# A change to a kernel

A Trainium2 kernel in Tile. Each change is traced through the code before it is run; then its result is given, and at the end why.

## The inputs

From the reference program:

~~~python
D_MODEL = 1024
BATCH = 1
SEQ = 1024
DEPTH = 2
N_MIXERS = 2
RMS_EPS = 1e-6
ROPE_THETA = 10000.0
Q_BLOCK = 128
MAX_POS_OFFSET = 4096
DA_HEADS = 8
DA_QK_DIM = 64
DA_V_DIM = 2 * DA_QK_DIM
DA_WIDTH = DA_HEADS * DA_V_DIM
MLA_HEADS = 8
MLA_Q_LORA = 384
MLA_KV_LORA = 256
MLA_NOPE = 128
MLA_ROPE = 64
MLA_V = 128
MLA_WIDTH = MLA_HEADS * MLA_V
MLA_IN = MLA_Q_LORA + MLA_KV_LORA + MLA_ROPE + MLA_WIDTH
DEPTH_2 = 1
HEAD_DIM = 64
A_GROUPS = 4
A_WIDTH = A_GROUPS * HEAD_DIM
CHUNK = 128
B_HEADS = 6
B_WIDTH = B_HEADS * HEAD_DIM
DIL_PAIRS = ((128, 1), (512, 4), (2048, 16))
C_HEADS_PER_GROUP = 2
C_GROUPS = len(DIL_PAIRS)
C_HEADS = C_GROUPS * C_HEADS_PER_GROUP
C_WIDTH = C_HEADS * HEAD_DIM
C_DILATIONS = tuple(d for (w, d) in DIL_PAIRS for _ in range(C_HEADS_PER_GROUP))
N_OFFSETS = DIL_PAIRS[0][0] // DIL_PAIRS[0][1] + 1
MIX_WIDTH = A_WIDTH + B_WIDTH + C_WIDTH
IN_WIDTH = 2 * A_WIDTH + 3 * B_WIDTH + 3 * C_WIDTH
D_FF = 2816
CONV_WIDTH = 3
EPS = 1e-6
def setup_inputs(seed=0):
    out = dict(first_inputs(seed))
    for name, value in second_inputs(seed + 1).items():
        if name != "x":
            out[name + "_2"] = value
    return out
def setup_inputs(seed=0):
    import zlib
    import numpy as np
    out = dict(_drawn_inputs(seed))
    spreads = {}
    factors = {'norm_g0': 5.215,
     'lam_q1': 125.824,
     'lam_k1': 64.0,
     'lam_q2': 8.0,
     'lam_k2': 8.0,
     'subln_g': 5.964,
     'ada_b1': 4.129,
     'norm_g1': 8.0,
     'q_a_norm_g': 8.0,
     'kv_a_norm_g': 8.0,
     'g_sgu_2': 5.542,
     'conv_b_2': 4.265,
     'b_sp_2': 2.851}
    for name, (base, spread) in spreads.items():
        noise = np.random.default_rng([zlib.crc32(name.encode()), seed]).standard_normal(out[name].shape)
        drawn = base * np.exp(spread * noise) if base else spread * noise
        out[name] = __import__('jax').numpy.asarray(drawn.astype(out[name].dtype))
    for name, factor in factors.items():
        out[name] = (out[name] * factor).astype(out[name].dtype)
    return out
~~~

## The kernel

This version passes the check below. Parts that the changes do not touch are left out, as marked.

~~~python
import math
from contextlib import ExitStack
from itertools import chain
import concourse.bass as bass
import concourse.tile as tile
from concourse import mybir
from concourse.masks import make_identity
F32 = mybir.dt.float32
F32R = mybir.dt.float32r
I32 = mybir.dt.int32
AF = mybir.ActivationFunctionType
ALU = mybir.AluOpType
AX = mybir.AxisListType.X
PSUM = bass.MemoryType.PSUM
DRAM = bass.MemoryType.DRAM
S = 1024
D = 1024
EPS = 1e-6
BIG = 1e30
ZMAX = 41.0
HP_A = HP_M = HP_C = HP_B = 0
LEAD = 0
ROPE_INV = [10000.0 ** (-i / 32.0) for i in range(32)]
SBUF_TAGS = {
    "h4": (4096, 16),
    "kk": (4096, 4),
    "qq": (4096, 4),
    "ab": (4096, 2),
    "pt": (8192, 4),
    "e": (4096, 3),
    "v": (8192, 1),
    "z": (4096, 2),
    "wr": (2048, 2),
    "wh": (4096, 2),
    "wl": (4096, 2),
    "tb": (4096, 2),
    "t2": (2048, 3),
    "tf": (2048, 3),
}
def alternate(a, b):
    for _ in a:
        next(b, None)
        yield
    yield from b
def drain(g):
    for _ in g:
        pass
def ahead(tc, gen, offset):
    if not offset:
        yield from gen
        return
    while True:
        with tc.high_priority(offset):
            x = next(gen, drain)
        if x is drain:
            return
        yield x
def merge(main, fill):
    for _ in range(LEAD):
        next(fill, None)
    for _ in main:
        next(fill, None)
    drain(fill)
def pace(main, total, early, fill, n):
    w = done = 0
    for x in main:
        w += x or 1
        if next(early, 0) == 0:
            while done < n * w / total:
                next(fill, None)
                done += 1
    drain(early)
    drain(fill)
class Net:
    def __init__(self, ctx, tc, a, stop=None):
        self.tc, self.nc, self.a, self.stop = tc, tc.nc, a, stop
        self.pools = {
            t: ctx.enter_context(tc.tile_pool(name=f"p_{t}", bufs=n)) for t, (_, n) in SBUF_TAGS.items()
        }
        self.cst = ctx.enter_context(tc.tile_pool(name="cst", bufs=1))
        self.sm = ctx.enter_context(tc.tile_pool(name="sm", bufs=4))
        self.ps_s = ctx.enter_context(tc.tile_pool(name="ps_s", bufs=2, space=PSUM))
        self.ps_m = ctx.enter_context(tc.tile_pool(name="ps_m", bufs=2, space=PSUM))
        self.dr = ctx.enter_context(tc.tile_pool(name="dr", bufs=1, space=DRAM))
        self.n = 0
        self.mod = {}
    def t(self, tag, shape, dt=F32):
        self.n += 1
        return self.pools[tag].tile(shape, dt, tag=tag, name=f"{tag}_{self.n}")
    def pm(self, shape=(128, 512), tag="m"):
        self.n += 1
        return self.ps_m.tile(list(shape), F32, tag=tag, name=f"{tag}_{self.n}")
    def pS(self, shape=(128, 1024)):
        self.n += 1
        return self.ps_s.tile(list(shape), F32, tag="s", name=f"s_{self.n}")
    def c(self, shape, name, dt=F32):
        return self.cst.tile(shape, dt, tag=name, name=name)
    def small(self, cols, tag):
        self.n += 1
        bufs = {"nm": 3, "sum": 4, "lse": 2, "ld": 1, "al": 2, "ss": 1}[tag]
        return self.sm.tile([128, cols], F32, tag=tag, name=f"{tag}_{self.n}", bufs=bufs)
    def scratch(self, shape, name):
        return self.dr.tile(shape, F32, tag=name, name=name)
    def lo(self, lo, src, hi, eng=None):
        (eng or self.nc.vector).tensor_sub(lo, src, hi.bitcast(F32))
    def wblock(self, src, k, m, lo_eng=None):
        return self.wload([src], k, m, lo_eng)
    def wload(self, srcs, k, m, lo_eng=None):
# ... lines 109 to 112 left out
        for k0 in range(0, k, step):
            n = min(step, k - k0)
            raw = self.t("wr", [128, n, m])
            for i, src in enumerate(srcs):
                nc.sync.dma_start(
                    raw[:, :, i * mm:(i + 1) * mm],
                    src[k0 * 128:(k0 + n) * 128].rearrange("(k p) m -> p k m", p=128))
            h = hi[:, k0:k0 + n]
            nc.scalar.copy(h, raw)
            self.lo(lo[:, k0:k0 + n], raw, h, lo_eng or nc.gpsimd)
        return [(hi[:, i], lo[:, i]) for i in range(k)]
    def mm3(self, out, ws, rs, start=True, stop=True):
        n, last = 0, 3 * len(ws) - 1
        for (wh, wl), (rh, rl) in zip(ws, rs):
            for l, r in ((wh, rh), (wh, rl), (wl, rh)):
                self.nc.tensor.matmul(out, l, r, start=start and n == 0, stop=stop and n == last)
                n += 1
    def setup(self):
        nc, a = self.nc, self.a
        eye = self.t("t2", [128, 128])
        make_identity(nc, eye)
        self.ident_r = self.c([128, 128], "ident_r", F32R)
        nc.scalar.copy(self.ident_r, eye)
        self.ident = self.ident_r.bitcast(F32)
        self.ones1 = self.c([128, 1], "ones_f")
        nc.vector.memset(self.ones1, 1.0)
        self.ones_r = self.c([128, 128], "ones_r", F32R)
        nc.vector.tensor_copy(self.ones_r, self.ones1.to_broadcast([128, 128]))
        self.eps = self.c([128, 1], "eps")
        nc.vector.memset(self.eps, EPS)
        self.halfpi = self.c([128, 1], "halfpi")
        nc.vector.memset(self.halfpi, math.pi / 2)
        self.inv = self.c([128, 1], "inv4")
        self.col = {}
    def columns(self, tile_name, width, names):
        nc, a = self.nc, self.a
        rows = self.t("t2", [128, 128])
        off = 0
        where = {}
        for nme in names:
            if nme.startswith("conv_w"):
                ap = a["conv_w_2"][0, int(nme[-1])]
            else:
                ap = a[nme]
                if len(ap.shape) == 2:
                    ap = ap[0]
            ap = ap.rearrange("(j p) -> j p", p=128)
            j = ap.shape[0]
            nc.sync.dma_start(rows[off:off + j], ap)
            where[nme] = (off, j)
            off += j
        ps = self.pm((128, 128))
        nc.tensor.transpose(ps[:, 0:off], rows[0:off], self.ident[0:off, 0:off])
        cols = self.c([128, width], tile_name)
        nc.vector.tensor_copy(cols[:, 0:off], ps[:, 0:off])
        for nme, (o, j) in where.items():
            self.col[nme] = cols[:, o:o + j]
    def mask_tile(self, name, op, pattern, mult):
        nc = self.nc
        m = self.t("t2", [128, 128])
        nc.gpsimd.memset(m, 0.0)
        nc.gpsimd.affine_select(m, m, pattern, op, -BIG, base=0, channel_multiplier=mult)
        out = self.c([128, 128], name, F32R)
        nc.scalar.copy(out, m)
        return out
    def rope_tables(self, nme):
        nc, a = self.nc, self.a
        inv = self.inv
        two_pi = 2 * math.pi
        c1 = 6.28125
        r1 = two_pi - c1
        c2 = float(int(r1 * 2 ** 20)) / 2 ** 20
        c3 = two_pi - c1 - c2
        magic = 12582912.0
        lim = 3.1415925
        pi = self.t("e", [128, S], I32)
        nc.sync.dma_start(pi, a[nme].to_broadcast([128, S]))
        ang = self.t("e", [128, S])
        nc.vector.tensor_copy(ang, pi)
        nc.vector.tensor_scalar_mul(ang, ang, inv[:, 0:1])
        k = pi.bitcast(F32)
        nc.vector.tensor_scalar_mul(k, ang, 1.0 / two_pi)
        nc.vector.tensor_scalar_add(k, k, magic)
        nc.vector.tensor_scalar_sub(k, k, magic)
        for cc in (c1, c2, c3):
            nc.vector.scalar_tensor_tensor(ang, k, -cc, ang, ALU.mult, ALU.add)
        nc.vector.tensor_scalar(ang, ang, lim, -lim, ALU.min, ALU.max)
        cos, sin = self.t("tb", [128, S]), self.t("tb", [128, S])
        nc.scalar.activation(k, ang, AF.Abs)
        nc.scalar.activation(cos, k, AF.Sin, bias=self.halfpi, scale=-1.0)
        nc.scalar.activation(sin, ang, AF.Sin)
        self.tabs = (cos, sin)
        self.tc.keep_in_program_order(nc.scalar.preload_act_table_set("natural_log_exp_and_others"))
    def sigmoid(self, sg, z, src):
        nc = self.nc
        nc.scalar.activation(sg, src, AF.Abs)
        nc.scalar.activation(sg, sg, AF.Exp, scale=-1.0)
        nc.scalar.activation(sg, sg, AF.Ln, bias=1.0)
        nc.vector.scalar_tensor_tensor(sg, z, 0.0, sg, ALU.min, ALU.subtract)
        nc.scalar.activation(sg, sg, AF.Exp)
    def silu_small(self, src, n, name):
        nc = self.nc
        out = self.c([128, n], name)
        t = self.small(n, "ss")
        self.sigmoid(t, src, src)
        nc.vector.tensor_mul(out, src, t)
        return out
    def modulation(self, cs, w, bcol, names, tags):
        nc = self.nc
        for g, nme in names:
            acc = self.t(tags[0], [128, 1024])
            for k in range(8):
                wt = self.t(tags[1], [128, 1024])
                nc.sync.dma_start(wt, w[k * 128:(k + 1) * 128, g * 1024:(g + 1) * 1024])
                if k == 0:
                    nc.vector.tensor_scalar_mul(acc, wt, cs[:, 0:1])
                else:
                    nc.vector.scalar_tensor_tensor(acc, wt, cs[:, k:k + 1], acc, ALU.mult, ALU.add)
                yield
            out = self.c([128, 8], nme)
            for i in range(2):
                ps = self.pm((128, 4, 128))
                for j in range(4):
                    b = 4 * i + j
                    nc.tensor.transpose(ps[:, j], acc[:, b * 128:(b + 1) * 128], self.ident)
                nc.vector.reduce_sum(out[:, 4 * i:4 * i + 4], ps, axis=AX)
            nc.vector.tensor_add(out, out, bcol[:, g * 8:(g + 1) * 8])
            self.mod[nme] = out
            yield
    def scale_col(self, g, scale, name):
        out = self.c([128, g.shape[1]], name)
        self.nc.vector.scalar_tensor_tensor(out, scale, 1.0, g, ALU.add, ALU.mult)
        return out
    def stat_acc(self, acc, x, gcol=None, first=False, eng=None):
        nc = self.nc
        if first:
            nc.scalar.activation(acc, x, AF.Square, scale=1.0 if gcol is None else gcol)
            return
        sq = self.t("tf", [128, 512])
        nc.scalar.activation(sq, x, AF.Square, scale=1.0 if gcol is None else gcol)
        (eng or nc.gpsimd).tensor_add(acc, acc, sq)
    def stat_sum(self, acc):
        nc = self.nc
        hi = self.t("t2", [128, 512], F32R)
        nc.scalar.copy(hi, acc)
        lo = self.t("tf", [128, 512], F32R)
        self.lo(lo, acc, hi)
        ps = self.pm()
        nc.tensor.matmul(ps, self.ones_r, hi, start=True, stop=False)
        nc.tensor.matmul(ps, self.ones_r, lo, start=False, stop=True)
        return ps
    def rsqrt_mean(self, out, sums, dim):
        nc = self.nc
        nc.scalar.activation(out, sums, AF.Ln, scale=1.0 / dim, bias=self.eps)
        nc.scalar.activation(out, out, AF.Exp, scale=-0.5)
        return out
    def stat_end(self, acc, dim):
        return self.rsqrt_mean(acc, self.stat_sum(acc), dim)
    def new_xt(self, tags):
        n = 8 // len(tags)
        tiles = [self.t(tag, [128, n, 512]) for tag in tags]
        return tiles, [t[:, i] for t in tiles for i in range(n)]
    def move_xt(self, xs, half, tiles, store):
        n = 8 // len(tiles)
        for g, t in enumerate(tiles):
            ap = xs[g * n * 128:(g + 1) * n * 128, half * 512:(half + 1) * 512].rearrange("(c p) t -> p c t", p=128)
            if store:
                self.nc.sync.dma_start(ap, t)
            else:
                self.nc.sync.dma_start(t, ap)
    def make_h(self, xt, rr, acol, bcol, scaled=None):
        nc = self.nc
        out = []
        for c in range(8):
            if scaled is None:
                t = self.t("tf", [128, 512])
                nc.vector.scalar_tensor_tensor(t, xt[c], acol[:, c:c + 1], rr, ALU.mult, ALU.mult)
            else:
                t = scaled[c]
            h = self.t("h4", [128, 2, 512], F32R)
            nc.scalar.activation(h[:, 0], t, AF.Identity, bias=bcol[:, c:c + 1])
            nc.vector.scalar_tensor_tensor(h[:, 1], t, bcol[:, c:c + 1], h[:, 0].bitcast(F32), ALU.add, ALU.subtract)
            out.append((h[:, 0], h[:, 1]))
        return out
    def load_x(self):
        nc, a = self.nc, self.a
        toks = []
        for i in range(8):
            tk = self.t(("kk", "qq")[i // 4], [128, 1024])
            nc.sync.dma_start(tk, a["x"][0, i * 128:(i + 1) * 128, :])
            toks.append(tk)
            if i == 0:
                nc.sync.dma_start(self.inv, a["inv4"])
                self.columns("cols_a", 88, ["c", "ada_b0", "norm_g0", "subln_g", "norm_g1", "ada_b1", "q_a_norm_g",
                                            "kv_a_norm_g", "c_2"])
        return toks
    def turn_x(self, toks, half):
        nc = self.nc
        tiles, xt = self.new_xt(("pt", "pt"))
        for c in range(8):
            ps = self.pm((128, 4, 128), "mf"[c % 2])
            for i in range(4):
                nc.tensor.transpose(ps[:, i], toks[half * 4 + i][:, c * 128:(c + 1) * 128], self.ident)
            nc.scalar.copy(xt[c], ps.rearrange("p a b -> p (a b)"))
        acc = self.t("t2", [128, 512])
        for c in range(8):
            self.stat_acc(acc, xt[c], first=c == 0)
        return tiles, xt, self.stat_end(acc, D)
    def proj(self, ws, hts, half, rows=128):
        ps = self.pm(tag="f")
        self.mm3(ps[0:rows], ws, hts[half])
        return ps
# ... lines 325 to 329 left out
        t1, t2 = self.t("tf", [128, 512]), self.t("tf", [128, 512])
# ... lines 331 to 395 left out
    def move(self, dst, src):
        self.nc.sync.dma_start(dst.bitcast(F32), src.bitcast(F32))
    def score(self, ps, q, j, kk, ks, stop=True):
        nc = self.nc
        nc.tensor.matmul(ps, q(0, j), kk[:, ks], start=True, stop=False)
        nc.tensor.matmul(ps, q(1, j), kk[:, ks], start=False, stop=stop)
    def v_tiles(self, w, cols, k, rs, perm=1, pair=False):
# ... lines 403 to 413 left out
        for half in range(2):
# ... lines 415 to 421 left out
            for i in range(4):
                nc.tensor.transpose(ps[:, i], src[:, i * 128:i * 128 + 128], self.ident)
            ks = slice(4 * half, 4 * half + 4)
            if pair:
# ... lines 426 to 434 left out
    def silu_block(self, w, cols, hts, box):
# ... lines 436 to 439 left out
        for half in range(2):
            zh = z[:, half * 512:half * 512 + 512]
            ps = self.proj(ws, hts, half)
            sg = self.t("tf", [128, 512])
            nc.scalar.copy(zh, ps)
            self.sigmoid(sg, zh, ps)
            nc.gpsimd.tensor_mul(zh, zh, sg)
            yield
    def exp_row(self, ps, scale):
        nc = self.nc
        nm = self.small(1, "nm")
        nc.vector.reduce_max(nm, ps, axis=AX, negate=True)
        nc.vector.tensor_scalar_mul(nm, nm, scale)
        e = self.t("e", [128, S])
        sm = self.small(1, "sum")
        nc.scalar.activation(e, ps, AF.Exp, bias=nm, scale=scale, accum_out=sm)
        nc.vector.reciprocal(sm, sm)
        return e, sm
    def pt_new(self, n=4):
        return [self.t("pt", [128, 4, 512], F32R) for _ in range(n)]
    def pt_fill(self, pts, p, slot, ktiles):
        nc = self.nc
        qs = slice(slot * 128, slot * 128 + 128)
        for g in range((ktiles + 3) // 4):
            n = min(4, ktiles - 4 * g)
            ps = self.pm((128, 4, 128))
            for i in range(n):
                kt = 4 * g + i
                nc.tensor.transpose(ps[:, i], p[:, kt * 128:(kt + 1) * 128], self.ident)
            hi, lo = pts[2 * g][:, 0:n, qs], pts[2 * g + 1][:, 0:n, qs]
            nc.scalar.copy(hi, ps[:, 0:n])
            self.lo(lo, ps[:, 0:n], hi)
    def pv(self, v, pts):
        ps = self.pm()
        self.mm3(ps, [(v[:, 0, k], v[:, 1, k]) for k in range(8)],
                 [(pts[2 * (k // 4)][:, k % 4], pts[2 * (k // 4) + 1][:, k % 4]) for k in range(8)])
        return ps
    def out_proj(self, w, ots, gcol, xs_in, xs_out, half, tags, stats, accs, box):
        nc = self.nc
        tiles, xt = self.new_xt(tags)
        box += [tiles, xt]
        self.move_xt(xs_in, half, tiles, False)
        for n in range(8):
            ws = self.wblock(w[:, n * 128:(n + 1) * 128], 8, 128)
            ps = self.pm(tag="f")
            self.mm3(ps, ws, ots)
            nc.vector.scalar_tensor_tensor(xt[n], ps, gcol[:, n:n + 1], xt[n], ALU.mult, ALU.add)
            for acc, gc in zip(accs, stats):
                self.stat_acc(acc, xt[n], None if gc is None else gc[:, n:n + 1], first=n == 0, eng=nc.vector)
            yield
        if xs_out is not None:
            self.move_xt(xs_out, half, tiles, True)
    def keep_o(self, o):
        t = self.t("h4", [128, 2, 512], F32R)
        self.nc.scalar.copy(t[:, 0], o)
        self.lo(t[:, 1], o, t[:, 0])
        return t[:, 0], t[:, 1]
    def put_o(self, o, od, c, half, ots):
        if ots is None:
            self.nc.sync.dma_start(od[c, :, half * 512:half * 512 + 512], o)
        else:
            ots[half][c] = self.keep_o(o)
    def load_o(self, od, half, cs, ots, fac=None):
        nc = self.nc
        sl = slice(half * 512, half * 512 + 512)
        for c in cs:
            raw = self.t("tf", [128, 512])
            nc.sync.dma_start(raw, od[c, :, sl])
            if fac is not None and c >= 5:
                fc = self.t("tf", [128, 512])
                g = c - 5
                for e in range(2):
                    nc.sync.dma_start(
                        fc[64 * e:64 * e + 64], fac[2 * g + e:2 * g + e + 1, sl].to_broadcast([64, 512]))
                nc.vector.tensor_mul(raw, raw, fc)
            ots[c] = self.keep_o(raw)
            if c % 2:
                yield
    def last_head(self, att, w0, w1, early, loads, proj):
        w = done = 0
        for x in att:
            w += x or 1
            if w <= w0:
                if next(early, drain) is drain:
                    next(loads, None)
                    next(loads, None)
            else:
                drain(early)
                drain(loads)
                while done * w1 < 8 * (w - w0):
                    next(proj, None)
                    done += 1
        drain(proj)
    def da_attention(self, h, kk, q, box, od, ots=None):
        nc = self.nc
        def end(o, half):
            nc.vector.tensor_mul(o, o, box[1][:, half * 512:half * 512 + 512])
            self.put_o(o, od, h, half, ots)
        for half in range(2):
            pts = self.pt_new()
            for slot in range(4):
                es = []
                for s in range(2):
                    ps = self.pS()
                    for kh in range(2):
                        ks = slice(kh * 512, kh * 512 + 512)
                        self.score(ps[:, ks], q[s], half * 4 + slot, kk[s], ks)
                    es.append(self.exp_row(ps, 0.125))
                (e0, r0), (e1, r1) = es
                nc.gpsimd.tensor_scalar(e1, e1, r1, self.neglam, ALU.mult, ALU.mult)
                nc.vector.scalar_tensor_tensor(e0, e0, r0, e1, ALU.mult, ALU.add)
                self.pt_fill(pts, e0, slot, 8)
                yield
            if half and ots is None:
                end(o, 0)
            ps = self.pv(box[0], pts)
            acc = self.t("t2", [128, 512])
            self.stat_acc(acc, ps, first=True)
            o = self.t("t2", [128, 512])
            nc.scalar.activation(o, ps, AF.Copy, scale=self.subg)
            rr = self.stat_end(acc, 128)
            nc.vector.tensor_mul(o, o, rr)
            if half or ots is not None:
                end(o, half)
    def lambdas(self):
        nc, a = self.nc, self.a
        lam = []
        for i in (1, 2):
            ta, tb = self.t("t2", [128, 64]), self.t("t2", [128, 64])
            nc.sync.dma_start(ta, a[f"lam_q{i}"].rearrange("(o n) -> o n", o=1).to_broadcast([128, 64]))
            nc.sync.dma_start(tb, a[f"lam_k{i}"].rearrange("(o n) -> o n", o=1).to_broadcast([128, 64]))
            nc.vector.tensor_mul(ta, ta, tb)
            l = self.c([128, 1], f"lam{i}")
            nc.vector.reduce_sum(l, ta, axis=AX)
            nc.scalar.activation(l, l, AF.Exp)
            lam.append(l)
        lam_init = 0.8 - 0.6 * math.exp(0.0)
        self.neglam = self.c([128, 1], "neglam")
        nc.vector.tensor_sub(self.neglam, lam[1], lam[0])
        nc.vector.tensor_scalar_add(self.neglam, self.neglam, -lam_init)
        self.subg = self.c([128, 1], "subg")
        nc.vector.tensor_scalar_mul(self.subg, self.col["subln_g"], 1.0 - lam_init)
    def layer0(self):
        nc, a = self.nc, self.a
        toks = self.load_x()
        cs = self.silu_small(self.col["c"], 8, "c_act")
        self.rope_tables("positions")
        mods = lambda *names: self.modulation(cs, a["ada_w0"], self.col["ada_b0"], names, ("h4", "h4"))
        tiles0, xt0, rr0 = self.turn_x(toks, 0)
        drain(mods((1, "scale0")))
        acol = self.scale_col(self.col["norm_g0"], self.mod["scale0"], "acol0")
        tiles1, xt1, rr1 = self.turn_x(toks, 1)
        space = [self.t("z", [128, 2, 512]), self.t("z", [128, 2, 512]), self.t("v", [128, 4, 512])]
        scaled = [t[:, i] for t in space for i in range(t.shape[1])]
        for c in range(8):
            nc.vector.scalar_tensor_tensor(scaled[c], xt0[c], acol[:, c:c + 1], rr0, ALU.mult, ALU.mult)
        drain(mods((0, "shift0")))
        shift = self.mod["shift0"]
        hts = [self.make_h(xt0, rr0, acol, shift, scaled), self.make_h(xt1, rr1, acol, shift)]
        xs0 = self.scratch([D, S], "xs0")
        for half, tiles in enumerate((tiles0, tiles1)):
            self.move_xt(xs0, half, tiles, True)
        if self.stop == "h0":
            return self.dump_h(hts)
        od = self.scratch([8, 128, S], "od0")
        w = a["w_in0"]
        def qk(h, box):
            box.append((yield from self.qk_rope(w, h * 128, 1024 + h * 128, hts)))
        def v(h, box):
            box.append((yield from self.v_tiles(w, 2048 + h * 128, 8, hts)))
        def z(h, box):
            yield from self.silu_block(w, 3072 + h * 128, hts, box)
        box = []
        drain(qk(0, box))
        self.lambdas()
        self.columns("cols_b", 56, ["b_ada_2", "final_norm_g"])
        self.columns("cols_c", 62, ["g_mix_2", "g_ffn_2", "g_sgu_2", "conv_b_2"])
        late = [(a["ada_w0"], "ada_b0", 2, "gate0")] + [
            (a["ada_w1"], "ada_b1", g, n) for g, n in ((1, "scale1"), (0, "shift1"), (2, "gate1"))]
        for h in range(7):
            (kq,), box, b2 = box, [], []
            fill = chain(v(h, b2), qk(h + 1, box), z(h, b2))
            if h < 4:
                wa, ba, g, nme = late[h]
                fill = chain(fill, self.modulation(cs, wa, self.col[ba], [(g, nme)], ("ab", "ab")))
            merge(ahead(self.tc, self.da_attention(h, *kq, b2, od), HP_A), fill)
        (kq,), b2 = box, []
        self.xs1 = self.scratch([D, S], "xs1")
        ots = [[None] * 8, [None] * 8]
        acc = self.t("z", [128, 2, 512])
        xbox = [[], []]
        proj = [
            self.out_proj(a["w_out0"], ots[half], self.mod["gate0"], xs0, self.xs1, half, tags, [None], [acc[:, half]],
                          xbox[half])
            for half, tags in enumerate((("kk", "kk", "ab", "ab"), ("pt", "pt")))]
        self.last_head(
            self.da_attention(7, *kq, b2, od, ots), 4, 4, chain(v(7, b2), z(7, b2)),
            self.load_o(od, 0, range(7), ots[0]), proj[0])
        drain(self.load_o(od, 1, range(7), ots[1]))
        acol = self.scale_col(self.col["norm_g1"], self.mod["scale1"], "acol1")
        res = []
        for half in range(2):
            drain(proj[half])
            res.append(self.make_h(xbox[half][1], self.stat_end(acc[:, half], D), acol, self.mod["shift1"]))
        return res
    def lora_norm(self, w, c0, n, dim, gcol, hts, tags):
        nc = self.nc
        accs = [self.t("t2", [128, 512]) for _ in range(2)]
        raws = []
        for b in range(n):
            ws = self.wblock(w[:, c0 + b * 128:c0 + (b + 1) * 128], 8, 128)
            raw = self.t("e", [128, S])
            for half in range(2):
                ps = self.proj(ws, hts, half)
                r = raw[:, half * 512:half * 512 + 512]
                nc.vector.tensor_copy(r, ps)
                self.stat_acc(accs[half], r, first=b == 0)
            raws.append(raw)
        rrs = [self.stat_end(acc, dim) for acc in accs]
        out = [[], []]
        for b in range(n):
            for half in range(2):
                x = self.t("tf", [128, 512])
                nc.vector.scalar_tensor_tensor(
                    x, raws[b][:, half * 512:half * 512 + 512], gcol[:, b:b + 1], rrs[half], ALU.mult, ALU.mult)
                t = self.t(tags[(2 * b + half) % len(tags)], [128, 2, 512], F32R)
                nc.scalar.copy(t[:, 0], x)
                self.lo(t[:, 1], x, t[:, 0])
                out[half].append((t[:, 0], t[:, 1]))
        return out
    def mla_kpe(self, w, c0, hts, kd):
        nc = self.nc
        ws = self.wload([w[:, c0:c0 + 64]] * 2, 8, 128)
        kpe = self.t("e", [128, S], F32R)
        for half in range(2):
            sl = slice(half * 512, half * 512 + 512)
            ps = self.proj(ws, hts, half)
            t = self.t("tf", [128, 512])
            nc.scalar.copy(t, ps)
            sw = self.t("tf", [128, 512])
            for r in range(4):
                o = r ^ 1
                nc.sync.dma_start(sw[32 * r:32 * r + 32], t[32 * o:32 * o + 32])
            nc.vector.tensor_mul(t, t, self.tabs[0][:, sl])
            nc.vector.scalar_tensor_tensor(sw, sw, self.sgn, self.tabs[1][:, sl], ALU.mult, ALU.mult)
            nc.vector.tensor_add(t, t, sw)
            hi = self.t("tf", [128, 512], F32R)
            nc.scalar.copy(hi, t)
            nc.scalar.copy(kpe[0:64, sl], hi[0:64].bitcast(F32))
# ... lines 689 to 691 left out
    def mla_qpe(self, wq, qa, qpe):
        nc = self.nc
        for g in range(2):
            ws = []
            for k in range(3):
                raw = self.t("wr", [128, 4, 64])
                src = wq[k * 128:(k + 1) * 128, g * 768:(g + 1) * 768].rearrange("p (h m) -> p h m", h=4)
                nc.sync.dma_start(raw, src[:, :, 128:192])
                if k == 0:
                    hi, lo = self.t("wh", [128, 3, 2, 128], F32R), self.t("wl", [128, 3, 2, 128], F32R)
                src = raw.rearrange("p h (i f) -> p i h f", i=2)
                h, l = (x[:, k].rearrange("p i (h f) -> p i h f", h=4) for x in (hi, lo))
                nc.scalar.copy(h, src)
                self.lo(l, src, h, nc.gpsimd)
                ws.append((hi[:, k], lo[:, k]))
            ab = [self.t("pt", [128, 2, S], F32R) for _ in range(2)]
            for half in range(2):
                sl = slice(half * 512, half * 512 + 512)
# ... lines 710 to 715 left out
    def split_psum(self, ps, dst):
        self.nc.scalar.copy(dst[:, 0], ps)
        self.lo(dst[:, 1], ps, dst[:, 0])
    def mla_head(self, h, wq, wkv, qa, ckv, qpe, box):
        nc = self.nc
        ws = self.wblock(wq[:, h * 192:h * 192 + 128], 3, 128)
        qn = []
        for half in range(2):
            t = self.t("h4", [128, 2, 512], F32R)
            self.split_psum(self.proj(ws, qa, half), t)
            qn.append(t)
            yield
        qp = []
        for hl in range(2):
            t = self.t("h4", [128, S], F32R)
            nc.sync.dma_start(t.bitcast(F32), qpe[h, hl:hl + 1].to_broadcast([2, 64, S]))
            qp.append(t)
        ws = self.wblock(wkv[:, h * 256:h * 256 + 128], 2, 128)
        kn = []
        for half in range(2):
            t = self.t("h4", [128, 2, 512], F32R)
            self.split_psum(self.proj(ws, ckv, half), t)
            kn.append(t)
            yield
        box += [qn, qp, kn]
    def mla_v(self, h, wkv, ckv, box):
        box.append((yield from self.v_tiles(wkv, h * 256 + 128, 2, ckv)))
    def mla_attention(self, h, qn, qp, kn, vbox, kpe, zd, od, ots=None):
        nc = self.nc
        scale = 192.0 ** -0.5
        for half in range(2):
            pts = self.pt_new()
            z = self.t("t2", [128, 512])
            nc.sync.dma_start(z, zd[h, :, half * 512:half * 512 + 512])
            for slot in range(4):
                qi = half * 4 + slot
                ql = slice(slot * 128, slot * 128 + 128)
                qs = slice(qi * 128, qi * 128 + 128)
                ps = self.pS()
                for kh in range(2):
                    ks = slice(kh * 512, kh * 512 + 512)
                    o = ps[:, ks]
                    q, k = qn[half], kn[kh]
                    nc.tensor.matmul(o, q[:, 0, ql], k[:, 0], start=True, stop=False)
                    nc.tensor.matmul(o, q[:, 0, ql], k[:, 1], start=False, stop=False)
                    nc.tensor.matmul(o, q[:, 1, ql], k[:, 0], start=False, stop=False)
                    nc.tensor.matmul(o, qp[0][:, qs], kpe[:, ks], start=False, stop=False)
                    nc.tensor.matmul(o, qp[1][:, qs], kpe[:, ks], start=False, stop=True)
                e, r = self.exp_row(ps, scale)
                nc.gpsimd.tensor_scalar(e, e, r, 1.0, ALU.mult, ALU.mult)
                self.pt_fill(pts, e, slot, 8)
                yield
            ps = self.pv(vbox[0], pts)
            o = self.t("t2", [128, 512])
            nc.vector.tensor_mul(o, ps, z)
            self.put_o(o, od, h, half, ots)
    def layer1(self, hts):
# ... lines 773 to 775 left out
        for r in range(4):
            nc.vector.memset(self.sgn[32 * r:32 * r + 32], -1.0 if r % 2 == 0 else 1.0)
        zd = self.scratch([8, 128, S], "zd")
        def zp():
            for h in range(8):
                box = []
                yield from self.silu_block(w, 704 + h * 128, hts, box)
                nc.sync.dma_start(zd[h], box[0])
        zg = zp()
        kd = self.scratch([128, S], "kd")
        qa = self.lora_norm(w, 0, 3, 384, self.col["q_a_norm_g"], hts, ("kk", "kk", "ab"))
        ckv = self.lora_norm(w, 384, 2, 256, self.col["kv_a_norm_g"], hts, ("qq",))
        qpe = self.scratch([8, 2, 64, S], "qpe")
        for g in (self.mla_kpe(w, 640, hts, kd), self.mla_qpe(a["w_q_b"], qa, qpe)):
            for _ in g:
                next(zg)
                next(zg)
        drain(zg)
        kpe = self.t("h4", [128, S], F32R)
        nc.sync.dma_start(kpe.bitcast(F32), kd)
        od = self.scratch([8, 128, S], "od1")
        cs2 = self.silu_small(self.col["c_2"], 8, "c2_act")
        mods = self.modulation(
            cs2, a["w_ada_2"][0], self.col["b_ada_2"],
            [(1, "scale_m"), (0, "shift_m"), (2, "gate_m"), (4, "scale_f"), (3, "shift_f"), (5, "gate_f")], ("tb", "tb"))
        def head(h, box):
            return self.mla_head(h, a["w_q_b"], a["w_kv_b"], qa, ckv, qpe, box)
        def some(g, n):
            for _ in range(n):
                if next(g, 0) == 0:
                    return
                yield
        box = []
        drain(head(0, box))
        for h in range(7):
            cur, box, vbox = box, [], []
            fill = alternate(chain(self.mla_v(h, a["w_kv_b"], ckv, vbox), head(h + 1, box)), some(mods, 8))
            merge(ahead(self.tc, self.mla_attention(h, *cur, vbox, kpe, zd, od), HP_M), fill)
        drain(mods)
        m2 = self.mod
        for nme in ("gate_m", "gate_f"):
            nc.vector.tensor_scalar_add(m2[nme], m2[nme], 1.0)
        fg = self.col["final_norm_g"]
        acol = self.scale_col(self.col["g_mix_2"], m2["scale_m"], "acol2")
        acol_f = self.c([128, 8], "acol2f")
        nc.vector.tensor_mul(acol_f, acol, fg)
        self.xs2 = self.scratch([D, S], "xs2")
        cur, vbox = box, []
        ots = [[None] * 8, [None] * 8]
        accs = [self.t("z", [128, 2, 512]) for _ in range(2)]
        xbox = [[], []]
        proj = [
            self.out_proj(a["w_out1"], ots[half], m2["gate1"], self.xs1, None, half, tags, [None, fg],
                          [accs[half][:, 0], accs[half][:, 1]], xbox[half])
            for half, tags in enumerate((("kk",) * 4, ("pt", "pt")))]
        self.last_head(
            self.mla_attention(7, *cur, vbox, kpe, zd, od, ots), 4, 4, self.mla_v(7, a["w_kv_b"], ckv, vbox),
            self.load_o(od, 0, range(7), ots[0]), proj[0])
        drain(self.load_o(od, 1, range(7), ots[1]))
        hts = []
        for half in range(2):
            drain(proj[half])
            tiles, xt = xbox[half]
            acc, accg = accs[half][:, 0], accs[half][:, 1]
            sums, sums_g = self.stat_sum(acc), self.stat_sum(accg)
            rr = self.rsqrt_mean(acc, sums, D)
            rr2 = self.t("tf", [128, 512])
            nc.vector.tensor_mul(rr2, rr, rr)
            nc.vector.tensor_mul(accg, sums_g, rr2)
            rf = self.rsqrt_mean(accg, accg, D)
            nc.vector.tensor_mul(rf, rf, rr)
            hts.append(self.make_h(xt, rf, acol_f, m2["shift_m"]))
            for c in range(8):
                nc.vector.scalar_tensor_tensor(xt[c], xt[c], fg[:, c:c + 1], rr, ALU.mult, ALU.mult)
            self.move_xt(self.xs2, half, tiles, True)
            if half == 0:
                self.rope_tables("positions_2")
        return hts
    def plain_block(self, w, c0, hts):
        ws = self.wblock(w[:, c0:c0 + 128], 8, 128)
        for half in range(2):
            yield self.proj(ws, hts, half)
    def gelu(self, ps, dst):
        nc = self.nc
        c1 = 2.0 * math.sqrt(2.0 / math.pi)
        nc.scalar.copy(dst, ps)
        t = self.t("tf", [128, 512])
        nc.scalar.activation(t, ps, AF.Square)
        nc.vector.tensor_scalar(t, t, 0.044715 * c1, c1, ALU.mult, ALU.add)
        nc.vector.tensor_mul(t, t, dst)
        sg = self.t("tf", [128, 512])
        self.sigmoid(sg, t, t)
        nc.gpsimd.tensor_mul(dst, dst, sg)
    def mixer_a(self, w, hts, od):
# ... lines 870 to 872 left out
        nc.gpsimd.affine_select(wsp, wsp, [[0, 4], [-1, 128]], ALU.is_ge, 0.0, base=0, channel_multiplier=1)
        ps = self.pm((128, 4, 128))
        for g in range(4):
            nc.tensor.transpose(ps[:, g], wsp[:, g], self.ident)
        wt = self.t("e", [128, 2, 512], F32R)
        self.split_psum(ps.rearrange("p g t -> p (g t)"), wt)
        bsp = self.t("t2", [128, 2, 128])
        for g in range(4):
            nc.sync.dma_start(
                bsp[64 * (g % 2):64 * (g % 2) + 64, g // 2], a["b_sp_2"][0, g:g + 1].to_broadcast([64, 128]))
        for b in range(2):
# ... lines 884 to 888 left out
            for half in range(2):
                ps = self.pm((128, 4, 128))
                for i in range(4):
                    nc.tensor.transpose(ps[:, i], vt[:, (4 * half + i) * 128:(4 * half + i + 1) * 128], self.ident)
                nc.scalar.copy(v[:, :, 4 * half:4 * half + 4].rearrange("p e n c -> p n e c"),
                               ps.rearrange("p n (e c) -> p n e c", e=2))
# ... lines 895 to 950 left out
    def mixer_v(self, w, cols, hts, perm, box):
        box.append((yield from self.v_tiles(w, cols, 8, hts, perm=perm, pair=True)))
    def fold(self, ps, y, e):
        nc = self.nc
        a0, b0 = 64 * e, 64 * (1 - e)
        t = self.t("t2", [128, 512])
        nc.scalar.copy(t[a0:a0 + 64], ps[b0:b0 + 64])
        yv = y[a0:a0 + 64]
        tv, pv = t[a0:a0 + 64], ps[a0:a0 + 64]
        if len(yv.shape) == 3:
            tv, pv = (x.rearrange("p (r i) -> p r i", r=yv.shape[1]) for x in (tv, pv))
        nc.vector.tensor_add(yv, pv, tv)
    def mixer_b_attention(self, p, kk, q, vbox, od, ots=None):
        nc = self.nc
        for half in range(2):
# ... lines 966 to 1003 left out
    def mixer_c_qk(self, w, g, d, hts, box):
        box += yield from self.qk_rope(w, 1664 + g * 128, 2048 + g * 128, hts, perm=d)
    def mixer_c_attention(self, g, d, kk, q, vbox, lse, od):
        nc = self.nc
        y = self.t("z", [128, S])
# ... lines 1009 to 1095 left out
        nc.vector.reduce_max(mx, lv, axis=AX)
# ... lines 1097 to 1101 left out
        nc.vector.reduce_sum(sm, lv, axis=AX)
# ... lines 1103 to 1106 left out
    def mixers(self, hts):
# ... lines 1108 to 1112 left out
        dil = (1, 4, 16)
        def qk(i, box):
            return self.mixer_c_qk(w, i, dil[i], hts, box) if i < 3 else self.mixer_b_qk(w, i - 3, hts, box)
        vcol = lambda i: 2432 + i * 128 if i < 3 else 1280 + (i - 3) * 128
        self.off_b = self.mask_tile("off_b", ALU.is_gt, [[-1, 128]], 1)
        ma = self.mixer_a(w, hts, od)
        box = []
# ... lines 1120 to 1141 left out
        acc = self.t("z", [128, 2, 512])
# ... lines 1143 to 1147 left out
        cs = (0, 1, 2, 3, 5, 6, 7)
        cur, vbox = box, []
# ... lines 1150 to 1158 left out
    def conv(self, ps, j):
        nc = self.nc
        col = lambda i: self.col[f"conv_w{i}"][:, j:j + 1]
        t = self.t("e", [128, S])
        nc.scalar.activation(t, ps, AF.Identity, scale=col(2), bias=self.col["conv_b_2"][:, j:j + 1])
        for i, sh in ((1, 1), (0, 2)):
            nc.vector.scalar_tensor_tensor(t[:, sh:], ps[:, 0:S - sh], col(i), t[:, sh:], ALU.mult, ALU.add)
        return t
# ... lines 1167 to 1244 left out
    def dump_h(self, hts):
        nc = self.nc
        for half in range(2):
            for c in range(8):
                t = self.t("t2", [128, 512])
                nc.vector.tensor_add(t, hts[half][c][0].bitcast(F32), hts[half][c][1].bitcast(F32))
                nc.sync.dma_start(self.a["out"][0, c * 128:(c + 1) * 128, half * 512:half * 512 + 512], t)
    def dump_x(self, xs):
        self.nc.sync.dma_start(self.a["out"][0], xs)
# ... lines 1254 to 1276 left out
def body(tc, a, stop=None):
    with ExitStack() as ctx:
        Net(ctx, tc, a, stop).run()
_INS = [
# ... lines 1281 to 1285 left out
def kernel(**inputs):
# ... lines 1287 to 1292 left out
    given["inv4"] = np.tile(np.array(ROPE_INV, np.float32), 4).reshape(128, 1)
    for n, v in given.items():
        arrays[f"in_{n}_dram"] = v
        aps[n] = nc.dram_tensor(f"in_{n}_dram", v.shape, mybir.dt.from_np(v.dtype), kind="ExternalInput").ap()
    aps["out"] = nc.dram_tensor("out_0_dram", (1, S, D), F32, kind="ExternalOutput").ap()
# ... lines 1298 to 1302 left out
~~~

## The check

Each version is built for the chip and then run in the instruction-level simulator with its race detector on. The run must end, and the outputs must be finite and agree with the reference within bounds. A version can fail by a data race, a semaphore race, a deadlock, NaN or inf, wrong values, a read of memory that it has not written, or a refusal by the build. The simulator fills memory that was never written with NaN and refuses most reads of bytes that still belong to an earlier tile. Tile gives a tile its slot at its first write; tiles of one tag take their slots in the order in which the code first writes them, while other ready work may be reordered; a deadlock over slots is found when the kernel is built.

## Change 1, to the kernel above

~~~diff
--- before.py
+++ after.py
@@ -55,6 +55,11 @@
         if x is drain:
             return
         yield x
+def some(g, n):
+    for _ in range(n):
+        if next(g, drain) is drain:
+            return
+        yield
 def merge(main, fill):
     for _ in range(LEAD):
         next(fill, None)
@@ -217,28 +222,31 @@
         self.sigmoid(t, src, src)
         nc.vector.tensor_mul(out, src, t)
         return out
-    def modulation(self, cs, w, bcol, names, tags):
+    def modulation(self, cs, w, bcol, names, acc_tag="t2", w_tag="wr", width=512):
         nc = self.nc
         for g, nme in names:
-            acc = self.t(tags[0], [128, 1024])
-            for k in range(8):
-                wt = self.t(tags[1], [128, 1024])
-                nc.sync.dma_start(wt, w[k * 128:(k + 1) * 128, g * 1024:(g + 1) * 1024])
-                if k == 0:
-                    nc.vector.tensor_scalar_mul(acc, wt, cs[:, 0:1])
-                else:
-                    nc.vector.scalar_tensor_tensor(acc, wt, cs[:, k:k + 1], acc, ALU.mult, ALU.add)
+            out = self.c([128, 8], nme)
+            self.mod[nme] = out
+            for c0 in range(0, 1024, width):
+                acc = self.t(acc_tag, [128, width])
+                for k in range(8):
+                    wt = self.t(w_tag, [128, width])
+                    nc.sync.dma_start(wt, w[k * 128:(k + 1) * 128, g * 1024 + c0:g * 1024 + c0 + width])
+                    if k == 0:
+                        nc.vector.tensor_scalar_mul(acc, wt, cs[:, 0:1])
+                    else:
+                        nc.vector.scalar_tensor_tensor(acc, wt, cs[:, k:k + 1], acc, ALU.mult, ALU.add)
+                    if k in (1, 3, 5):
+                        yield
+                for i in range(0, width, 512):
+                    ps = self.pm((128, 4, 128))
+                    for j in range(4):
+                        nc.tensor.transpose(ps[:, j], acc[:, i + j * 128:i + (j + 1) * 128], self.ident)
+                    o = (c0 + i) // 128
+                    nc.vector.reduce_sum(out[:, o:o + 4], ps, axis=AX)
+                if c0 + width == 1024:
+                    nc.vector.tensor_add(out, out, bcol[:, g * 8:(g + 1) * 8])
                 yield
-            out = self.c([128, 8], nme)
-            for i in range(2):
-                ps = self.pm((128, 4, 128))
-                for j in range(4):
-                    b = 4 * i + j
-                    nc.tensor.transpose(ps[:, j], acc[:, b * 128:(b + 1) * 128], self.ident)
-                nc.vector.reduce_sum(out[:, 4 * i:4 * i + 4], ps, axis=AX)
-            nc.vector.tensor_add(out, out, bcol[:, g * 8:(g + 1) * 8])
-            self.mod[nme] = out
-            yield
     def scale_col(self, g, scale, name):
         out = self.c([128, g.shape[1]], name)
         self.nc.vector.scalar_tensor_tensor(out, scale, 1.0, g, ALU.add, ALU.mult)
@@ -503,10 +511,10 @@
         nc = self.nc
         sl = slice(half * 512, half * 512 + 512)
         for c in cs:
-            raw = self.t("tf", [128, 512])
+            raw = self.t("wr", [128, 512])
             nc.sync.dma_start(raw, od[c, :, sl])
             if fac is not None and c >= 5:
-                fc = self.t("tf", [128, 512])
+                fc = self.t("wr", [128, 512])
                 g = c - 5
                 for e in range(2):
                     nc.sync.dma_start(
@@ -584,11 +592,11 @@
         toks = self.load_x()
         cs = self.silu_small(self.col["c"], 8, "c_act")
         self.rope_tables("positions")
-        mods = lambda *names: self.modulation(cs, a["ada_w0"], self.col["ada_b0"], names, ("h4", "h4"))
+        mods = lambda *names: self.modulation(cs, a["ada_w0"], self.col["ada_b0"], names, "e", "h4", 1024)
         tiles0, xt0, rr0 = self.turn_x(toks, 0)
+        tiles1, xt1, rr1 = self.turn_x(toks, 1)
         drain(mods((1, "scale0")))
         acol = self.scale_col(self.col["norm_g0"], self.mod["scale0"], "acol0")
-        tiles1, xt1, rr1 = self.turn_x(toks, 1)
         space = [self.t("z", [128, 2, 512]), self.t("z", [128, 2, 512]), self.t("v", [128, 4, 512])]
         scaled = [t[:, i] for t in space for i in range(t.shape[1])]
         for c in range(8):
@@ -614,15 +622,14 @@
         self.lambdas()
         self.columns("cols_b", 56, ["b_ada_2", "final_norm_g"])
         self.columns("cols_c", 62, ["g_mix_2", "g_ffn_2", "g_sgu_2", "conv_b_2"])
-        late = [(a["ada_w0"], "ada_b0", 2, "gate0")] + [
-            (a["ada_w1"], "ada_b1", g, n) for g, n in ((1, "scale1"), (0, "shift1"), (2, "gate1"))]
+        late = chain(
+            self.modulation(cs, a["ada_w0"], self.col["ada_b0"], [(2, "gate0")]),
+            self.modulation(cs, a["ada_w1"], self.col["ada_b1"], [(1, "scale1"), (0, "shift1"), (2, "gate1")]))
         for h in range(7):
             (kq,), box, b2 = box, [], []
-            fill = chain(v(h, b2), qk(h + 1, box), z(h, b2))
-            if h < 4:
-                wa, ba, g, nme = late[h]
-                fill = chain(fill, self.modulation(cs, wa, self.col[ba], [(g, nme)], ("ab", "ab")))
+            fill = alternate(chain(v(h, b2), qk(h + 1, box), z(h, b2)), some(late, 4 if h else 8))
             merge(ahead(self.tc, self.da_attention(h, *kq, b2, od), HP_A), fill)
+        drain(late)
         (kq,), b2 = box, []
         self.xs1 = self.scratch([D, S], "xs1")
         ots = [[None] * 8, [None] * 8]
@@ -797,14 +804,9 @@
         cs2 = self.silu_small(self.col["c_2"], 8, "c2_act")
         mods = self.modulation(
             cs2, a["w_ada_2"][0], self.col["b_ada_2"],
-            [(1, "scale_m"), (0, "shift_m"), (2, "gate_m"), (4, "scale_f"), (3, "shift_f"), (5, "gate_f")], ("tb", "tb"))
+            [(1, "scale_m"), (0, "shift_m"), (2, "gate_m"), (4, "scale_f"), (3, "shift_f"), (5, "gate_f")])
         def head(h, box):
             return self.mla_head(h, a["w_q_b"], a["w_kv_b"], qa, ckv, qpe, box)
-        def some(g, n):
-            for _ in range(n):
-                if next(g, 0) == 0:
-                    return
-                yield
         box = []
         drain(head(0, box))
         for h in range(7):
~~~

### Trace

1. The hunks, in the diff's order.
- A module-level `some(g, n)` is added: at most n steps of a generator.
- `modulation` now takes `acc_tag="t2", w_tag="wr", width=512`. It creates `out` and sets `self.mod[nme]` first, loops over column chunks, and yields at k = 1, 3, 5 and at each chunk's end. It uses PSUM tag "m".
- `load_o`: `raw` and `fc` move from "tf" (3 slots) to "wr" (2 slots), 2048 bytes each.
- `layer0`: `mods` uses "e" and "h4" with width 1024, and `turn_x(toks, 1)` comes before `drain(mods((1, "scale0")))`.
- `layer0`: `late` is one chain spread over seven heads through `alternate` and `some`, followed by `drain(late)`.
- `layer1`: the tags ("tb", "tb") and the local `some` go.

2. Indices in `modulation`. With width 512, c0 is 0 then 512, and a weight tile is [128, 512] F32 = 2048 bytes, exactly a "wr" slot; the accumulator also fills a "t2" slot exactly. The inner loop has only i = 0, reading `acc` columns 0:128 through 384:512. `o = (c0 + i) // 128` is 0, then 4, so `out[:, 0:4]` and `out[:, 4:8]` are written. The bias add runs only when c0 + 512 == 1024, after both. With width 1024, c0 = 0, i is 0 and 512, o is 0 and 4, and the add follows both. The source slice `g*1024 + c0` reaches 6143 for g = 5, and `bcol` 40:48 matches it. Every column is written before the add, and k = 0 overwrites `acc`, so no stale sum enters.

3. Is a column in `self.mod` read before it is complete? The dictionary entry now exists early. `scale0` and `shift0` are drained before use. `gate0`, `scale1`, `shift1` and `gate1` are first used after `drain(late)`. The `_m` and `_f` names are used after `drain(mods)`. Each reader is therefore traced after the writers.

4. Step count of `late`. One chunk gives 3 + 1 = 4 yields, a name gives 8, and four names give 32. Head 0 takes 8 and heads 1 to 6 take 4 each: 8 + 24 = 32. `some` compares against `drain` while `modulation` yields None, so it does not stop early. `alternate` advances b once per step, and if a ends it continues with `yield from b`, still once per step.

5. Can the three "t2" slots run out in `da_attention`? At a half's end the code holds `acc`, `o` and the `hi` of `stat_sum`: all three slots. A modulation accumulator alive there would be a fourth, and its transposes' "m" tile would come after the PSUM tile that needs `hi`: a cycle. The attention yields 8 times. The first half's end lies between yields 4 and 5.
- Head 0: fill steps 1 to 4 run chunk 0 through its transposes and reduction, all before that half's end. Steps 5 to 8 run chunk 1 beside `o` of half 0, which makes two slots. Step 8 finishes chunk 1 before `end(o, 0)` and the second half's three tiles.
- Head 3 (middle): steps 1 to 4 are one whole chunk, with no older `o` held since the previous head ended it. Steps 5 to 8 take none.
- Head 6: steps 29 to 32, the same.

The four yields per chunk meet the four slots per half, so no accumulator crosses a half's end.

6. Same question in `mla_attention`. `z` is held over a half and `o` is added at its end. Six names give 48 steps, 8 per head over heads 0 to 5; head 6 gets none. Chunk 0 uses steps 1 to 4 and chunk 1 steps 5 to 8. During the slots the printed holders are `z` plus the accumulator, two; at the end `z` plus `o`, two. One slot remains for the filler. `silu_block`, in layer 0's filler, and `mla_head`, in this one, show "tf" and "h4". The source tile of `v_tiles` and parts of `qk_rope` are left out, so their "t2" use cannot be counted.

7. Two "wr" slots. `modulation` consumes each weight tile before its next yield. In `wload` the raw tile is consumed by the copy and the `lo` subtraction in the same trip, with no yield printed. `load_o` holds `raw`, at most with `fc`, until `keep_o`, which precedes the yield: two tiles, two slots. With c = 5, `fc` is filled by two DMAs to partitions 0:64 and 64:128, then multiplied over 128. For even c such as 6, no yield comes, but `raw` is dead after `keep_o`. No later-traced instruction is needed for a slot to free.

8. The moved `turn_x`. It needs two more "pt" tiles, 4 of 4. Its "t2" need is `rr0`, its own `acc` and `hi`: three of three, as `rr0` was also live there before the move. `drain(mods(...))` after it touches "e", "h4" and PSUM "m", no "t2". The "e" tiles `pi` and `ang` of `rope_tables` are finished in code order; one 4096-byte accumulator fits in three slots. The "h4" weight tiles are dead before `make_h` claims its 16. `xt0` stays in its "pt" tiles until `make_h` and the store.

9. Is `tb` affected? Layer 1 no longer writes it; `rope_tables("positions_2")` claims it after the old tables' readers. The global `some` serves `layer1`, with its yield behaviour unchanged. "ab" simply loses users. No tag size or count changes, so the SBUF sum stays put.

10. Engines and ordering. In `modulation`, the new operands are VectorE on SBUF, fp32 transposes to PSUM, a VectorE reduction out of it, and sync-queue DMAs into SBUF. The PSUM tile [128, 4, 128] F32 is 2048 bytes, one bank, which the Trainium skill gives under "PSUM — Partial Sum Buffer" as the limit of a matmul output. All are tracked tiles, so slot reuse by a DMA waits for the earlier readers.

11. Weighing. The riskiest new access is the "t2" accumulator held across yields beside the three tiles of `stat_end`; `if k in (1, 3, 5): yield` with `some(late, 4 if h else 8)` closes it by ending each chunk exactly at a half. The small remaining doubt is unseen "t2" use in the filler, which would show as a slot deadlock. Nothing printed leads to a failure, and a pass is forecast.

Verdict before the run: it passes the check (chance of passing: 88 in 100).

### Result

The version passed the check.

## Why change 1 passed

A near version deadlocked:

~~~text
DeadlockException: Deadlock detected!
Tile wr_286_1398 (needed by I-1399, InstDMACopy from kernel.py::122) is waiting for a slot of tag 'wr' of pool 'p_wr' (bufs=2); all of that tag's slots are held by wr_253_1251, wr_254_1254.
Tile t2_233_1165 (needed by I-1166, InstTensorCopy from kernel.py::264) is waiting for a slot of tag 't2' of pool 'p_t2' (bufs=3); all of that tag's slots are held by t2_168_839, t2_231_1161, t2_232_1163.
Tile e_280_1376 (needed by I-1378, InstActivation from kernel.py::462) is waiting for a slot of tag 'e' of pool 'p_e' (bufs=3); all of that tag's slots are held by e_242_1187, e_257_1265, e_276_1364.
[cut]
~~~

From that version to this one:

~~~diff
--- before.py
+++ after.py
@@ -146,5 +146,4 @@
         self.eps = self.c([128, 1], "eps")
         nc.vector.memset(self.eps, EPS)
-        self.tc.keep_in_program_order(nc.scalar.preload_act_table_set("natural_log_exp_and_others"))
         self.halfpi = self.c([128, 1], "halfpi")
         nc.vector.memset(self.halfpi, math.pi / 2)
@@ -238,5 +237,5 @@
                     else:
                         nc.vector.scalar_tensor_tensor(acc, wt, cs[:, k:k + 1], acc, ALU.mult, ALU.add)
-                    if k % 2:
+                    if k in (1, 3, 5):
                         yield
                 for i in range(0, width, 512):
@@ -246,5 +245,7 @@
                     o = (c0 + i) // 128
                     nc.vector.reduce_sum(out[:, o:o + 4], ps, axis=AX)
-            nc.vector.tensor_add(out, out, bcol[:, g * 8:(g + 1) * 8])
+                if c0 + width == 1024:
+                    nc.vector.tensor_add(out, out, bcol[:, g * 8:(g + 1) * 8])
+                yield
     def scale_col(self, g, scale, name):
         out = self.c([128, g.shape[1]], name)
@@ -627,5 +628,5 @@
         for h in range(7):
             (kq,), box, b2 = box, [], []
-            fill = alternate(chain(v(h, b2), qk(h + 1, box), z(h, b2)), some(late, 5))
+            fill = alternate(chain(v(h, b2), qk(h + 1, box), z(h, b2)), some(late, 4 if h else 8))
             merge(ahead(self.tc, self.da_attention(h, *kq, b2, od), HP_A), fill)
         drain(late)
@@ -811,5 +812,5 @@
         for h in range(7):
             cur, box, vbox = box, [], []
-            fill = alternate(chain(self.mla_v(h, a["w_kv_b"], ckv, vbox), head(h + 1, box)), some(mods, 7))
+            fill = alternate(chain(self.mla_v(h, a["w_kv_b"], ckv, vbox), head(h + 1, box)), some(mods, 8))
             merge(ahead(self.tc, self.mla_attention(h, *cur, vbox, kpe, zd, od), HP_M), fill)
         drain(mods)
~~~

The place most likely to break is the end of a half in `da_attention`. There `acc`, `o` and the `hi` of `stat_sum` take all three "t2" slots, so a live modulation accumulator would be a fourth. Now `if k in (1, 3, 5):` and a `yield` after the reductions make each chunk four steps, the last of which includes its transposes. `some(late, 4 if h else 8)` fits these steps to the four slots of each half.

The near version yielded at every odd k. Its fourth step stopped after k = 7, before the transposes. In head 0 the accumulator was therefore live when half 0 ended. Its `some(late, 5)` also began chunks that stayed open over a half's end.

The message fits: `t2_233_1165` waits while `t2_168_839`, `t2_231_1161` and `t2_232_1163` hold the slots. These are likely `hi`, the old accumulator, `acc` and `o`. The accumulator's transposes need an "m" tile first written after the one for `stat_sum`, whose matmuls need `hi`, so the cycle closes. The "wr" and "e" waits are likely consequences.

The deciding rule, three slots first written in code order, comes from the code and the builder's stated behaviour. No chip run is shown.

The trace in hindsight. The forecast was right. Step 5 decided it: it counted `acc`, `o` and `hi` as three of three, named the PSUM "m" cycle, and showed chunks ending at yields 4 and 8. Step 4's 8 + 24 = 32 recounts correctly, as does step 6's 48 steps over six heads. One clause of step 9 is false: layer 1 still writes "tb", since `layer1` itself calls `self.rope_tables("positions_2")`; only its modulation left that tag, and the outcome does not turn on it. Steps 6 and 11 left open the "t2" use of the omitted lines of `v_tiles` and `qk_rope`; the pass settles that these leave no slot deadlock in this version.

To carry over. When filler work is interleaved with a main generator and both draw on one small tag, count the live tiles at every yield and at the main's peak, checking that the filler's last yield before each peak comes after its accumulator's last reader, as it does here because the steps per chunk match the main's slots before the peak.
